# A change to a kernel

A Trainium2 kernel in raw Bass. Each change is traced through the code before it is run; then its result is given, and at the end why.

## The inputs

From the reference program:

~~~python
D_MODEL = 1024
BATCH = 1
SEQ = 512
DEPTH = 2
CTX_LEN = 256
GRID_W = 64
D_MIX = D_MODEL
D_CONV = D_MIX // 2
CONV_WIDTH = 31
H_MLSTM = 4
D_MLSTM = D_MIX - D_CONV
HD_MLSTM = D_MLSTM // H_MLSTM
MLSTM_CHUNK = 64
N_GATES = 4
EVEN_IN = 2 * D_CONV + 4 * D_MLSTM + N_GATES * H_MLSTM
D_POOL = D_MIX // 4
POOL_WINDOWS = (2, 4, 8, 16)
POOL_GROUP = D_POOL // len(POOL_WINDOWS)
HEAD_DIM = 128
N_Q_HEADS = (D_MIX - D_POOL) // HEAD_DIM
N_KV_HEADS = 2
Q_PER_KV = N_Q_HEADS // N_KV_HEADS
D_Q = N_Q_HEADS * HEAD_DIM
D_KV = N_KV_HEADS * HEAD_DIM
ODD_IN = D_POOL + D_Q + 2 * D_KV
Q_BLOCK = 128
ROPE_THETA = 10000.0
D_FF = 256 * ((8 * D_MODEL // 3 + 255) // 256)
FFN_CONV_WIDTH = 3
N_EVEN = (DEPTH + 1) // 2
N_ODD = DEPTH // 2
EPS = 1e-6
ADA_STD = 0.5
kernel_name = 'hybrid_conv_mlstm_pool_gqa_dit_block'
~~~

The reference program's inputs, by name, type and shape:

~~~text
x: float32 [1, 512, 1024]
c: float32 [1, 1024]
ctx: float32 [1, 256, 1024]
c_ctx: float32 [1024]
ada_w: float32 [2, 1024, 6144]
ada_b: float32 [2, 6144]
mix_pre_g: float32 [2, 1024]
mix_post_g: float32 [2, 1024]
ffn_pre_g: float32 [2, 1024]
ffn_post_g: float32 [2, 1024]
ffn_w_in: float32 [2, 1024, 5632]
ffn_conv_w: float32 [2, 3, 2816]
ffn_w_out: float32 [2, 2816, 1024]
even_w_in: float32 [1, 1024, 3088]
even_w_out: float32 [1, 1024, 1024]
conv_dw_w: float32 [1, 31, 512]
conv_ln_g: float32 [1, 512]
conv_ln_b: float32 [1, 512]
mlstm_gate_b: float32 [1, 4, 4]
mlstm_norm_g: float32 [1, 512]
odd_w_in: float32 [1, 1024, 1536]
odd_w_out: float32 [1, 1024, 1024]
pool_w: float32 [1, 4, 64, 64]
pool_scale: float32 [1, 256]
q_norm_g: float32 [1, 128]
k_norm_g: float32 [1, 128]
~~~

## The kernel

This version passes the check below. Parts that the changes do not touch are left out, as marked.

~~~python
from collections import namedtuple
from contextlib import ExitStack
import numpy as np
import concourse.bass as bass
from concourse import mybir
F32 = mybir.dt.float32
F32R = mybir.dt.float32r
ALU = mybir.AluOpType
ACT = mybir.ActivationFunctionType
AX = mybir.AxisListType
P = 128
D = 1024
# ... lines 13 to 15 left out
T = LAT + CTX
NT = T // P
NL = LAT // P
# ... lines 19 to 27 left out
N_Q, N_KV = 6, 2
# ... lines 29 to 41 left out
class Steps:
    def __init__(self, eng, sem):
        self.eng, self.sem, self.count, self.reg, self.per, self.first = eng, sem, 0, None, 0, 0
    def done(self, ins):
        self.count += 1
        ins.then_inc(self.sem, 1)
        return self.value()
    def value(self):
        return self.count if self.reg is None else self.reg * self.per + self.count
    def wait(self, value=None):
        self.eng.wait_ge(self.sem, self.value() if value is None else value)
# ... lines 53 to 120 left out
ITEMS += [("X", h - 1, 0) if q == "X" else ("S", h, q) for h in range(1, HEADS) for q in (0, 1, 2, 3, 4, 5, "X")]
PAIRS = {"out0": (2, 0, 1, 3), "out1": (1, 2, 0, 3)}
def build(nc, a, out):
# ... lines 124 to 126 left out
    with ctx:
        used = {}
        def sem(name):
            if name not in used:
                used[name] = ctx.enter_context(nc.semaphore(name))
            return used[name]
# ... lines 133 to 167 left out
        ADA = at[0]
# ... lines 169 to 238 left out
        ptile = place("ptile", [P, 2, T], offset=A0 + 68480)
        pT = place("pT", [P, 2, T], offset=A0 + 74624)
        q_lo = place("q_lo", [P, 8, LAT], F32R, offset=A0)
        k_lo = place("k_lo", [P, N_KV, T], F32R, offset=A0 + 16384)
        q_hi = [place(f"q_hi{q}", [P, LAT], F32R, offset=W_EDGE + 2048 * q if q < 4 else A0 + 34304 + 2048 * (q - 4))
                for q in range(N_Q)]
        k_hi = place("k_hi", [P, N_KV, T], F32R, offset=ADA + 9216)
        acol = place("acol", [P, 36], offset=ADA)
        arow = place("arow", [P, 24, 4], offset=ADA + 256)
        minus = place("minus", [P, 24], offset=ADA + 640)
        acc = ctx.enter_context(nc.psum_tensor("acc", [P, 2, 2, 2 * 512], F32))
# ... lines 250 to 261 left out
        h_ready, h0_ready = sem("h_ready"), sem("h0_ready")
# ... lines 263 to 367 left out
        def _(sp):
# ... lines 369 to 448 left out
            for l in range(2):
# ... lines 450 to 478 left out
                for g, off, count, chunks in SEGMENTS[l]:
# ... lines 480 to 497 left out
                    elif ahead:
# ... lines 499 to 629 left out
        def token_products(pe, name, lhs, ready, freed=None, amid=None, begun=False):
# ... lines 631 to 634 left out
            for a in range(2):
                if a and t.edge:
                    for j in range(nt):
# ... lines 638 to 640 left out
                        elif j >= 2:
# ... lines 642 to 684 left out
        def _(pe):
# ... lines 686 to 810 left out
            for z, (kind, hd, q) in enumerate(ITEMS):
# ... lines 812 to 820 left out
                elif not z:
# ... lines 822 to 887 left out
            def head_sums(first_tile, end_tile, to):
                for m in range(first_tile, end_tile):
                    pe.wait_ge(sem("asq_ready"), m + 1)
                    tiles, first = (NL, NL * (m % 2)) if m < N_Q else (NT, NT * (m - N_Q))
# ... lines 892 to 907 left out
            def heads_23():
                pe.wait_ge(sem("rot_taken"), 1)
                pe.wait_ge(sem("sums_taken"), 1)
                head_sums(2, 4, bank(own, 0, 1))
                rotated(1, other)
            def heads_45():
                psum_free(pe, U["vin"])
                pe.wait_ge(sem("rot_taken"), 2)
                head_sums(4, 6, bank(other, 0, 0))
                rotated(2, other)
            product(pe, U["in1"] + 2, G["in1"] + 4, h, always, segs=SEGS[LAT], amid=heads_01)
            product(pe, U["in1"] + 3, G["in1"] + 6, h, always, segs=SEGS[LAT], amid=heads_23)
            tile_wait("down02", 2)
            pe.wait_ge(sem("sums_taken"), 2)
            product(pe, U["kin"], G["kin"], h, always, amid=heads_45)
            def scores(n):
                hd, i = divmod(n, NL)
                if n >= 2:
                    pe.wait_ge(sem("score_exp"), n - 1)
                if not i:
                    pe.wait_ge(sem("query_low"), hd + 1)
                    pe.wait_ge(sem("qk_ready"), hd // 3 + 1)
                c = slice(i * P, (i + 1) * P)
                for q, (w, x_) in enumerate(((q_hi[hd][:, c], k_hi), (q_hi[hd][:, c], k_lo), (q_lo[:, 2 + hd, c], k_hi))):
                    for t0, t1 in SEGS[T]:
                        last = nc.tensor.matmul(acc[:, 0, n % 2, t0:t1], w, x_[:, hd // 3, t0:t1], start=(q == 0), stop=(q == 2))
                last.then_inc(sem("score_full"), 1)
            u, n = U["vin"], G["vin"]
            psum_free(pe, u)
            pe.wait_ge(low, n + 6)
            pe.wait_ge(sem("sums_taken"), 3)
            for j in range(NT):
                if j == 2:
                    pe.wait_ge(sem("rot_taken"), 3)
                c = slice((j % 4) * 256, (j % 4) * 256 + 256)
                for k in range(KD):
                    slot = (n + k // 4) % 4
                    for q, (w, x) in enumerate(((w_hi, h_hi), (w_hi, h_lo), (w_lo, h_hi))):
                        last = nc.tensor.matmul(acc[:, u % 2, j // 4, c], x[:, k, j * P:(j + 1) * P], w[:, slot, k % 4, :],
                                                start=(k == 0 and q == 0), stop=(k == KD - 1 and q == 2))
                if j == 3:
                    last.then_inc(sem("v_tiles"), 1)
                if j == NT - 1:
                    last.then_inc(unit_done, 1)
                if j == 0:
                    psum_free(pe, U["att"])
                    pe.wait_ge(sem("pooled"), 1)
                    for m in range(2):
                        last = nc.tensor.matmul(bank(own, m, 0), poolw[:, m, :], pu[:, m, 8:8 + LAT], start=True, stop=True)
                    last.then_inc(sem("pool_full"), 1)
                    pe.wait_ge(sem("rot_taken"), 3)
                    head_sums(N_Q, N_Q + 1, bank(other, 1, 1))
                if j == 1:
                    head_sums(N_Q + 1, N_Q + 2, bank(other, 1, 1))
                    rotated(3, own)
                if j == 3:
                    pe.wait_ge(sem("pool_taken"), 1)
                    pe.wait_ge(sem("rot_taken"), 4)
                    pe.wait_ge(sem("kdiag_ready"), 2)
                    for m in range(2):
                        for t0, t1 in SEGS[T]:
                            last = nc.tensor.matmul(acc[:, own, m, t0:t1], ones[:, :], adiag[:, m, t0:t1], start=True, stop=True)
                    last.then_inc(sem("kb_full"), 1)
                if j == 4:
                    pe.wait_ge(sem("v_taken"), 1)
                    scores(0)
            u = U["att"]
            psum_free(pe, u + 1)
            scores(1)
            def values(n):
                hd, i = divmod(n, NL)
                pe.wait_ge(sem("pT_ready"), n + 1)
                if hd >= 2 and i == 0:
                    pe.wait_ge(h_ready, HEADS + hd - 1)
                c = (hd % 2) * 512 + i * P
                for j in range(NT):
                    last = nc.tensor.matmul(acc[:, 1, 1, c:c + P], v1[:, j, (hd // 3) * HD:(hd // 3 + 1) * HD],
                                            pT[:, n % 2, j * P:(j + 1) * P], start=(j == 0), stop=(j == NT - 1))
                if n < N_Q * NL - 1:
                    last.then_inc(sem("pv_done"), 1)
                else:
                    last.then_inc(unit_done, 2)
            def first_out(n):
                pe.wait_ge(low, G["out1"] + 5)
                pe.wait_ge(h_ready, HEADS + 2)
                for j in (n % 2, n % 2 + 2):
                    last = token_step(pe, "out1", h, 0, 0, j)
# ... lines 995 to 1010 stand in the diff
            values(N_Q * NL - 1)
            token_products(pe, "out1", h, lambda k: pe.wait_ge(h_ready, HEADS + k - 1) if k >= 2 else pe.wait_ge(sem("pool_low"), 1),
                           begun=True)
            ffn(1, "out1", LAT)
        @block.scalar
        def _(act):
            sa = Steps(act, sem("act_step"))
            mods_flat = mods[:, :, :, :, :].rearrange("p l c k s -> p l (c k) s")
            def take_high(n, i=0):
                if n >= N_GRANULES:
                    return
                act.wait_ge(raw_full[n % 2], loaded(n, i))
                dst = w_of(n)[0]
                nc.scalar.activation(dst, raw[:, n % 2], ACT.Copy).then_inc(high, 1)
            def unit_high(n, i=0):
                take_high(n, i)
                take_high(n + 1, i)
            def take_ada(l, u, c, i=0):
                bias = (vec0, vec1)[l]
                nv = len(c.vectors)
                for q in range(4):
                    t = 4 * c.cols + q + 4 * c.per_cols * i
                    at_ = 1008 + nv * q
                    dst = mods_flat[:, l, bass.ds(t, 1), :] if nv == 2 else mods_flat[:, l, bass.ds(t, 1), c.vectors[0]]
                    src = acc[:, u % 2, 0, at_:at_ + nv]
                    last = nc.scalar.activation(dst, src.unsqueeze(1) if nv == 2 else src, ACT.Identity, bias=bias[:, bass.ds(t, 1)])
                last.then_inc(ada_out, 1)
            def x_squares(j, q, dst):
                if q:
                    act.wait_ge(sem("x_square"), q)
                nc.scalar.activation(dst, x[:, j, :], ACT.Square, scale=1.0 / 32, accum_out=xsq[:, j:j + 1]
                                     ).then_inc(sem("x_square"), 1)
                act.wait_ge(sem("x_square"), q + 1)
                nc.scalar.activation(xroot[:, 0, j:j + 1], xsq[:, j:j + 1], ACT.Sqrt, bias=eps[:, 0:1]).then_inc(x_root, 1)
            def tile_half(name, j, l, comp):
                q = TOK[name].chain + j
                s_ = stream(j)
                act.wait_ge(turned, q + 1)
                if j >= 2:
                    act.wait_ge(h_tile, q - 1)
                for k in range(4, KD):
                    last = nc.scalar.activation(tb[j % 2][:, k, :], turned_bank(name, j, k), ACT.Identity,
                                                bias=mods[:, l, comp, k, s_:s_ + 1], scale=mods[:, l, comp + 1, k, s_:s_ + 1])
                last.then_inc(t_other, 1)
            def tile_high(name, j):
                act.wait_ge(t_ready, KD + TOK[name].chain + j + 1)
                act.wait_ge(t_other, TOK[name].chain + j + 1)
                nc.scalar.activation(h_hi[:, :, j * P:(j + 1) * P], tb[j % 2][:, :, :], ACT.Copy).then_inc(t_high, 1)
            def y_squares(name, a, j):
                t = TOK[name]
                if name[:3] == "out":
                    tiles_full(act, name, a, j)
                    src = tile_bank(name, a, j)
                else:
                    tile_taken(act, name, a, j)
                    src = y[:, j, 512 * a:512 * a + 512]
                q = t.squares + a * t.nt + j
                if q:
                    act.wait_ge(y_square, q)
                nc.scalar.activation(junk[:, :], src, ACT.Square, scale=1.0 / 32, accum_out=ysq[:, j, a:a + 1]
                                     ).then_inc(y_square, 1)
            def token_part(name, a):
                t, n = TOK[name], G[name]
                for g in range(t.half):
                    granule_used(act, name, a * t.half + g)
                    take_high(n + a * t.half + g + 4)
            def edge(name, l, comp):
                t, n = TOK[name], G[name]
                nt, half, on = t.nt, t.half, name != "down12"
                behind = 1 if name[:3] == "out" else 2
                for g in range(name == "out0", half - 1):
                    granule_used(act, name, g)
                    take_high(n + g + 4)
                for j in range(nt):
                    y_squares(name, 0, j)
                granule_used(act, name, half - 1)
                take_high(n + half + 3)
                if on:
                    take_high(n + half + 4)
                nc.scalar.activation(mark[:, 5:6], eps[:, 0:1], ACT.Sqrt)
# ... lines 1091 to 1216 left out
            sa.wait()
            sa.done(nc.scalar.activation(rows[0:8, 1, :], rows[0:8, 1, :], ACT.Exp, scale=-1.0))
            sa.wait()
# ... lines 1220 to 1284 left out
            def conv_high(t):
                sa.wait()
# ... lines 1287 to 1377 left out
            def square_heads(first_tile, end_tile):
                for m in range(first_tile, end_tile):
                    if m >= 2:
                        act.wait_ge(sem("asq_used"), m - 1)
                    src, tokens = (inb[:, 2 + m, :], LAT) if m < N_Q else (kT[:, m - N_Q, :], T)
# ... lines 1383 to 1415 left out
            square_heads(N_Q, N_Q + N_KV)
# ... lines 1417 to 1431 left out
            def head_high(hd):
                if hd < N_Q - 1:
                    act.wait_ge(sem("pv_done"), NL * (hd + 1))
# ... lines 1435 to 1438 left out
            for n in range(N_Q * NL):
                hd, i_ = divmod(n, NL)
                act.wait_ge(sem("score_max"), n + 1)
                nc.scalar.activation(arow[:, n, 1:2], arow[:, n, 0:1], ACT.Copy, scale=minus[:, n:n + 1]).then_inc(sem("score_bias"), 1)
                act.wait_ge(sem("score_bias"), n + 1)
                if n >= 2:
                    act.wait_ge(sem("pT_full"), n - 1)
                nc.scalar.activation(ptile[:, n % 2, :], acc[:, 0, n % 2, 0:T], ACT.Exp, bias=arow[:, n, 1:2],
                                     scale=acol[:, n:n + 1], accum_out=arow[:, n, 2:3]).then_inc(sem("score_exp"), 1)
# ... lines 1448 to 1452 left out
                elif n == 1:
# ... lines 1454 to 1456 left out
            head_high(N_Q - 1)
# ... lines 1458 to 1460 left out
        def _(dve):
# ... lines 1462 to 1465 left out
            def ada_sums(c, of, i=0, first=0, end=KD):
# ... lines 1467 to 1469 left out
                for k in range(first, end):
                    if k % 2 == 0:
                        dve.wait_ge(ada_full[k // 2], 16 * (seq + 1) + 16 * c.per_seq * i)
                    for e, x_ in enumerate(c.vectors):
# ... lines 1474 to 1476 left out
                        else:
                            if k % 2 == 0:
                                dve.wait_ge(ada_used, used(k - 1))
                            else:
                                sd.wait(sd.value() - (nv - 1))
# ... lines 1482 to 1503 left out
            def x_normed(j, q):
                dve.wait_ge(x_root, q + 1)
                sd.done(nc.vector.reciprocal(xroot[:, 1, j:j + 1], xroot[:, 0, j:j + 1]))
                sd.wait()
# ... lines 1508 to 1522 left out
            def summed(name, g, a, j):
# ... lines 1524 to 1531 left out
                elif g:
# ... lines 1533 to 1569 left out
            def edge(name, l, comp, rows_in):
# ... lines 1571 to 1601 left out
                def added(j):
# ... lines 1603 to 1608 left out
                    sd.done(nc.vector.reciprocal(yroot[:, 1, j:j + 1], yroot[:, 0, j:j + 1]))
                    sd.wait()
# ... lines 1611 to 1618 left out
                def last_added(j):
# ... lines 1620 to 1635 left out
                    sd.done(nc.vector.reciprocal(yroot[:, 1, j:j + 1], yroot[:, 0, j:j + 1]))
                    sd.wait()
# ... lines 1638 to 1701 left out
            def ada_1_sums(e):
                o = 2 + e
                dve.wait_ge(ada0_in[o], 16)
                for k in range(KD):
                    for x_ in range(2):
# ... lines 1707 to 1709 left out
                        else:
                            sd.wait(sd.value() - 1)
# ... lines 1712 to 1716 left out
            def first_mods(p):
# ... lines 1718 to 1721 left out
                elif p == 1:
# ... lines 1723 to 1731 left out
                else:
                    sd.done(ins)
                    sd.wait()
# ... lines 1735 to 1774 left out
            def conv_pair(t, lows):
                dve.wait_ge(sem("sig_used"), t // 2 + 1)
                sd.wait()
                for w in range(TAPS):
# ... lines 1779 to 1782 left out
                    for t_ in (t, t + 1):
# ... lines 1784 to 1787 left out
                        else:
                            sd.wait(sd.value() - 1)
                            sd.done(nc.vector.scalar_tensor_tensor(dst, src, tap, dst, ALU.mult, ALU.add))
                sd.wait()
# ... lines 1792 to 1803 left out
            sd.wait()
            def scan(dst, src, op, other):
                sd.done(nc.vector.tensor_tensor_scan(dst[0][:, con], src[0][:, con], src[0][:, con], 0.0, op, other))
                back = sd.done(nc.vector.tensor_tensor_scan(dst[1][:, ::-1], src[1][:, ::-1], src[1][:, ::-1], 0.0, op, other))
                sd.wait(back)
                sd.done(nc.vector.tensor_tensor_scan(dst[0][:, lat], src[0][:, lat], src[0][:, lat],
                                                     dst[0][:, T - 1:T], op, other))
                sd.wait()
# ... lines 1812 to 1815 left out
            sd.wait()
# ... lines 1817 to 1819 left out
            sd.wait()
# ... lines 1821 to 1833 left out
            for t in range(1, 4):
                sd.wait()
# ... lines 1836 to 1842 left out
            def conv_inverse(c):
                dve.wait_ge(sem("ln_rooted"), 1)
                sd.done(nc.vector.reciprocal(ln_root[:, c:c + 256], ln_root[:, c:c + 256]))
            def conv_normed(t):
                sd.wait()
# ... lines 1848 to 1857 left out
            def head_low(hd):
                dve.wait_ge(sem("mix_high"), hd + 1)
                vt(h_lo[:, 4 + hd, :], merged[hd][:, :], h_hi[:, 4 + hd, :].bitcast(F32), ALU.subtract).then_inc(h_ready, 1)
# ... lines 1861 to 1876 left out
            def forward_sums(hd):
# ... lines 1878 to 1888 left out
                sd.wait()
# ... lines 1890 to 1892 left out
                sd.wait()
                sd.done(nc.vector.reciprocal(den[:, 1], den[:, 1]))
                sd.wait()
# ... lines 1896 to 1907 left out
            def head_inverse(hd):
                dve.wait_ge(sem("hss_ready"), hd + 1)
                sd.done(nc.vector.tensor_scalar(hss[:, 1, :], hss[:, 0, :], 1.0 / HD, EPS, ALU.mult, ALU.add))
                sd.wait()
                nc.vector.reciprocal(hss[:, 1, :], hss[:, 1, :]).then_inc(sem("hss_recip"), 1)
# ... lines 1913 to 1923 left out
            for z, (kind, hd, q) in enumerate(ITEMS):
                dve.wait_ge(sem("slot_full"), z + 1)
                if kind == "X":
# ... lines 1927 to 1937 left out
                if q == 1 and hd >= 2:
                    head_low(hd - 2)
# ... lines 1940 to 1954 left out
            head_low(last - 1)
# ... lines 1956 to 1970 left out
            head_low(last)
# ... lines 1972 to 1977 left out
            def ffn(l, tokens):
# ... lines 1979 to 1982 left out
                for g, off, count, chunks in SEGMENTS[l]:
                    tile, pair = sum(FFN_GROUPS[:g]) + 2 * off, FT // 2 * l + sum(FFN_GROUPS[:g]) // 2 + off
                    with turns(dve, count) as i:
# ... lines 1986 to 1994 left out
                        for w in range(3):
                            for m in range(2):
                                c = ffn_cw[:, l, bass.ds(2 * i + (w * FT + tile + m), 1)]
                                if w:
                                    sd.wait(sd.value() - 1)
# ... lines 2000 to 2040 left out
            sd.wait()
            psum_read(dve, U["in1"])
            sd.done(nc.vector.tensor_copy(pu[:, :, 8:8 + LAT], inb[:, 0:2, :]))
            sd.wait()
            sd.done(vt(ps2[:, :, 1:PW], pu[:, :, 0:PW - 1], pu[:, :, 1:PW], ALU.add))
            sd.wait()
# ... lines 2047 to 2053 left out
            def rotary(v, s_, m):
                dve.wait_ge(sem("rot_full"), v + 1)
                if not m and v:
                    dve.wait_ge(sem("query_turned"), 2 * v)
                x_ = inb[:, 2 + 2 * v + m, :] if v < 3 else kT[:, m, 0:LAT]
                g = vec1[:, 82 + v // 3:83 + v // 3]
                ins = vt(rt1[:, m, :], bank(s_, m, 1), rope[:, 1, :], ALU.mult)
                sd.done(nc.vector.scalar_tensor_tensor(x_, x_, g, rope[:, 0, :], ALU.mult, ALU.mult))
                if m:
                    ins.then_inc(sem("rot_taken"), 1)
                    dve.wait_ge(sem("rot_taken"), v + 1)
                else:
                    ins.then_inc(sem("rot_half"), 1)
                    dve.wait_ge(sem("rot_half"), v + 1)
                sd.wait()
                ins = vt(x_, x_, rt1[:, m, :], ALU.add)
                if v < 3:
                    ins.then_inc(sem("query_turned"), 1)
                else:
                    sd.done(ins)
            def query_low(q):
                dve.wait_ge(sem("query_high"), q + 1)
                vt(q_lo[:, 2 + q, :], inb[:, 2 + q, :], q_hi[q][:, :].bitcast(F32), ALU.subtract).then_inc(sem("query_low"), 1)
            def queries_low(v):
                query_low(2 * v)
                query_low(2 * v + 1)
            def key_low(m):
                dve.wait_ge(sem("keys_high"), m + 1)
                vt(k_lo[:, m, :], kT[:, m, :], k_hi[:, m, :].bitcast(F32), ALU.subtract).then_inc(sem("qk_ready"), 1)
            dve.wait_ge(sem("tab_in"), 16 * 6)
            head_means(1, bank(other, 0, 1), slice(0, 8))
            rotary(0, own, 0)
            rotary(0, own, 1)
            unit_low(n + 8)
            sd.wait()
            sd.done(vt(ps2[0:64, 0, c8], ps2[0:64, 0, c8], icnt[0:64, 0, :], ALU.mult))
            sd.done(vt(ps2[64:128, 0, c8], ps4[64:128, 0, c8], icnt[64:128, 0, :], ALU.mult))
            sd.done(vt(ps2[:, 1, 4:PW - 3], ps4[:, 1, 2:PW - 5], ps4[:, 1, 6:PW - 1], ALU.add))
            head_means(2, bank(own, 0, 1), slice(8, 16))
            rotary(1, other, 0)
            rotary(1, other, 1)
            unit_low(n + 10)
            queries_low(0)
            sd.wait()
            sd.done(vt(ps4[:, 1, c8], ps2[:, 1, 4:4 + LAT], ps2[:, 1, 12:12 + LAT], ALU.add))
            sd.wait()
            sd.done(vt(ps4[64:128, 1, c8], ps4[64:128, 1, c8], icnt[64:128, 1, :], ALU.mult))
            sd.done(vt(ps4[0:64, 1, c8], ps2[0:64, 1, c8], icnt[0:64, 1, :], ALU.mult))
            sd.wait()
            vt(pu[:, 0, c8], ps2[:, 0, c8], pu[:, 0, c8], ALU.subtract)
            vt(pu[:, 1, c8], ps4[:, 1, c8], pu[:, 1, c8], ALU.subtract).then_inc(sem("pooled"), 1)
            head_means(3, bank(other, 0, 0), slice(16, 24))
            rotary(2, other, 0)
            rotary(2, other, 1)
            queries_low(1)
            dve.wait_ge(sem("pool_full"), 1)
            for m in range(2):
                last = nc.vector.tensor_scalar(ps2[:, m, 0:LAT], bank(own, m, 0), vec1[:, 80 + m:81 + m], None, ALU.mult)
            last.then_inc(sem("pool_taken"), 1)
            queries_low(2)
            head_means(4, bank(other, 1, 1), slice(NL * N_Q, 36))
            dve.wait_ge(sem("sums_taken"), 4)
            nc.vector.reciprocal(acol[:, :], acol[:, :]).then_inc(recip, 1)
            rotary(3, own, 0)
            dve.wait_ge(root, 1)
            for m in range(2):
                c = NL * N_Q + NT * m
                vt(adiag[:, m, :].rearrange("p (j t) -> p j t", t=P), ident[:, :].unsqueeze(1).to_broadcast([P, NT, P]),
                   acol[:, c:c + NT].unsqueeze(2).to_broadcast([P, NT, P]), ALU.mult).then_inc(
                       sem("kdiag_ready"), 1)
            rotary(3, own, 1)
            sd.done(nc.vector.tensor_scalar(kT[:, :, LAT:T], kT[:, :, LAT:T], vec1[:, 83:84], None, ALU.mult))
            sd.done(nc.vector.tensor_scalar(minus[:, :], acol[:, 0:NL * N_Q], -scale, None, ALU.mult))
            sd.done(nc.vector.tensor_scalar(acol[:, 0:NL * N_Q], acol[:, 0:NL * N_Q], scale, None, ALU.mult))
            unit_low(n + 12)
            sd.wait()
            dve.wait_ge(sem("kb_full"), 1)
            for m in range(N_KV):
                vt(kT[:, m, :], kT[:, m, :], acc[:, own, m, 0:T], ALU.mult).then_inc(sem("keys_scaled"), 1)
            key_low(0)
            key_low(1)
            def head_low(hd):
                dve.wait_ge(sem("o_high"), hd + 1)
# ... lines 2137 to 2159 stand in the diff
            head_low(N_Q - 1)
            dve.wait_ge(h_ready, HEADS + N_Q)
            nc.vector.tensor_copy(mark[:, 7:8], ident[:, 0:1]).then_inc(set_free[0], 1)
            nc.vector.tensor_copy(mark[:, 8:9], ident[:, 0:1]).then_inc(set_free[1], 1)
            edge("out1", 1, 3, 80)
            ffn(1, LAT)
            edge("down12", 1, 0, 96)
        @block.gpsimd
        def _(pool):
            nc.gpsimd.memset(mark[:, 9:10], 0.0).then_inc(low, 4)
            nc.gpsimd.memset(mark[:, 10:11], 0.0).then_inc(ada_used, 4)
            pool.wait_ge(h0_ready, KD)
            for first, end in ((0, U_LAT), (U_LAT + LAT, U_CTX), (U_CTX + CTX, U_LEN)):
                ins = nc.gpsimd.memset(conv_u[:, :, first:end], 0.0)
            ins.then_inc(sem("conv_zero"), 1)
            pool.wait_ge(unit_done, U["turned"] + 1)
            pool.wait_ge(sem("m_out"), 32)
            nc.gpsimd.memset(v_tok[:, :, :, HD:VW], 1.0).then_inc(sem("v_ones"), 1)
            for kind, hd, q in ITEMS:
                if kind == "S":
                    s_tile = ORDER[q]
                    for e, (d, t0, t1) in STEPS[q]:
                        if t0 <= s_tile * P < t1:
                            pool.wait_ge(sem("e_ready"), 16 * hd + e + 1)
                            block_ = probs[e % 4][:, s_tile * P - t0:s_tile * P - t0 + P]
                            sign = -1 if d else 1
                            nc.gpsimd.affine_select(out=block_, in_=block_, compare_op=ALU.is_ge, fill=0.0, base=0,
                                                    pattern=[[sign, P]], channel_multiplier=-sign).then_inc(sem("e_masked"), 1)
_INS = ("x", "c", "ctx", "c_ctx", "ada_w", "ada_b", "mix_pre_g", "mix_post_g", "ffn_pre_g", "ffn_post_g", "ffn_w_in",
        "ffn_conv_w", "ffn_w_out", "even_w_in", "even_w_out", "conv_dw_w", "conv_ln_g", "conv_ln_b", "mlstm_gate_b",
        "mlstm_norm_g", "odd_w_in", "odd_w_out", "pool_w", "pool_scale", "q_norm_g", "k_norm_g")
def constants():
    freq = HD // 4
    inv = (10000.0 ** (-np.arange(freq, dtype=np.float32) / np.float32(freq))).astype(np.float32)
    t = np.arange(LAT)
    row, col = (t // 64).astype(np.float32), (t % 64).astype(np.float32)
    angle = np.concatenate([row[:, None] * inv, col[:, None] * inv], axis=-1).astype(np.float32)
    of_pair = np.arange(HD) // 2
    rope = np.stack([np.cos(angle)[:, of_pair].T, np.sin(angle)[:, of_pair].T]).astype(np.float32)
    rotate = np.zeros((P, P), np.float32)
    even = np.arange(0, P, 2)
    rotate[even + 1, even] = -1.0
    rotate[even, even + 1] = 1.0
    count = np.zeros((2, P, LAT), np.float32)
    for g, w in enumerate(WINDOWS):
        n = np.clip(t + w // 2, 0, LAT) - np.clip(t - w // 2, 0, LAT)
        count[g // 2, 64 * (g % 2):64 * (g % 2) + 64] = 1.0 / n
    return {"identity": np.eye(P, dtype=np.float32), "rope": rope, "rotate": rotate, "pool_count": count}
def kernel(**inputs):
    import concourse.bacc as bacc
    from concourse.bass_utils import run_bass_kernel_spmd
    nc = bacc.Bacc("TRN2", target_bir_lowering=False, num_devices=1, dynamic_dma_scratch_size=1024)
    arrays, a = {}, {}
    for name, x in [(n, inputs[n]) for n in _INS] + list(constants().items()):
        x = np.ascontiguousarray(x)
        arrays[f"in_{name}"] = x
        a[name] = nc.dram_tensor(f"in_{name}", x.shape, mybir.dt.from_np(x.dtype), kind="ExternalInput").ap()
    out = nc.dram_tensor("out_x", (1, LAT, D), F32, kind="ExternalOutput").ap()
    build(nc, a, out)
    r = run_bass_kernel_spmd(nc, [arrays], core_ids=[0])
    return r.results[0]["out_x"]
~~~

## The check

Each version is built for the chip and then run in the instruction-level simulator with its race detector on. The run must end, and the outputs must be finite and agree with the reference within bounds. A version can fail by a data race, a semaphore race, a deadlock, NaN or inf, wrong values, a read of memory that it has not written, or a refusal by the build. The simulator fills memory that was never written with NaN and refuses most reads of bytes that still belong to an earlier tile.

## Change 1, to the kernel above

~~~diff
--- before.py
+++ after.py
@@ -995,16 +995,16 @@
                 if n == N_Q * NL - 1:
                     last.then_inc(part_used, 1)
             for n in range(N_Q * NL):
+                if n + 2 < N_Q * NL:
+                    scores(n + 2)
+                elif n == N_Q * NL - 2:
+                    first_out(n)
                 pe.wait_ge(sem("pn_ready"), n + 1)
                 if n >= 1:
                     pe.wait_ge(sem("pT_ready"), n)
                 for j in range(NT):
                     last = transpose(acc[:, 1, 0, j * P:(j + 1) * P], ptile[:, n % 2, j * P:(j + 1) * P])
                 last.then_inc(sem("pT_full"), 1)
-                if n + 2 < N_Q * NL:
-                    scores(n + 2)
-                elif n == N_Q * NL - 2:
-                    first_out(n)
                 if n:
                     values(n - 1)
             first_out(N_Q * NL - 1)
@@ -2137,23 +2137,28 @@
                 c = (hd % 2) * 512
                 vt(h_lo[:, 2 + hd, 0:LAT], acc[:, 1, 1, c:c + 512], h_hi[:, 2 + hd, 0:LAT].bitcast(F32), ALU.subtract
                    ).then_inc(h_ready, 1)
-            for n in range(N_Q * NL + 1):
-                if n < N_Q * NL:
-                    dve.wait_ge(sem("score_full"), n + 1)
-                    nc.vector.reduce_max(arow[:, n, 0:1], acc[:, 0, n % 2, 0:T], AX.X).then_inc(sem("score_max"), 1)
-                if n >= 1:
-                    dve.wait_ge(sem("pT_full"), n)
-                    if n >= 3:
-                        dve.wait_ge(sem("pv_done"), n - 2)
-                    nc.vector.tensor_copy(pT[:, (n - 1) % 2, :], acc[:, 1, 0, 0:T]).then_inc(sem("pT_ready"), 1)
-                if n < N_Q * NL:
-                    dve.wait_ge(sem("score_exp"), n + 1)
-                    sd.done(nc.vector.reciprocal(arow[:, n, 3:4], arow[:, n, 2:3]))
-                    sd.wait()
-                    nc.vector.tensor_scalar(ptile[:, n % 2, :], ptile[:, n % 2, :], arow[:, n, 3:4], None, ALU.mult
-                                            ).then_inc(sem("pn_ready"), 1)
-                    if n % NL == 3 and n > NL:
-                        head_low(n // NL - 1)
+            def maximum(n):
+                dve.wait_ge(sem("score_full"), n + 1)
+                nc.vector.reduce_max(arow[:, n, 0:1], acc[:, 0, n % 2, 0:T], AX.X).then_inc(sem("score_max"), 1)
+            def take_turned(n):
+                dve.wait_ge(sem("pT_full"), n + 1)
+                if n >= 2:
+                    dve.wait_ge(sem("pv_done"), n - 1)
+                nc.vector.tensor_copy(pT[:, n % 2, :], acc[:, 1, 0, 0:T]).then_inc(sem("pT_ready"), 1)
+            maximum(0)
+            for n in range(N_Q * NL):
+                dve.wait_ge(sem("score_exp"), n + 1)
+                sd.done(nc.vector.reciprocal(arow[:, n, 3:4], arow[:, n, 2:3]))
+                if n + 1 < N_Q * NL:
+                    maximum(n + 1)
+                if n:
+                    take_turned(n - 1)
+                sd.wait()
+                nc.vector.tensor_scalar(ptile[:, n % 2, :], ptile[:, n % 2, :], arow[:, n, 3:4], None, ALU.mult
+                                        ).then_inc(sem("pn_ready"), 1)
+                if n % NL == 3 and n > NL:
+                    head_low(n // NL - 1)
+            take_turned(N_Q * NL - 1)
             dve.wait_ge(sem("pool_high"), 1)
             vt(h_lo[:, 0:2, 0:LAT], ps2[:, :, 0:LAT], h_hi[:, 0:2, 0:LAT].bitcast(F32), ALU.subtract).then_inc(sem("pool_low"), 1)
             unit_low(G["vin"] + 4)
~~~

### Trace

1. The hunks in order.
- PE loop over `n` in 0..23 (`N_Q * NL` = 24): `scores(n + 2)`, or at n = 22 `first_out(22)`, moves from after the six transposes to the top of the trip, ahead of the waits on `pn_ready` and `pT_ready`. Score PSUM is `acc[:, 0, n % 2]`, transposes use `acc[:, 1, 0]`, values use `acc[:, 1, 1]`.
- DVE loop: the row maximum of tile n+1 (`score_full`, `score_max`, `arow[:, n, 0:1]`) now follows the reciprocal of tile n. `take_turned(n-1)` (`pT_full`, `pv_done`, `pT`, `pT_ready`) comes between that and the scaling of tile n (`pn_ready`). `maximum(0)` precedes the loop and `take_turned(23)` follows it.
- No buffer, shape or instruction kind is new. Only positions and index names change.

2. DVE counts. `take_turned(m)` waits `pT_full >= m + 1` and, for m >= 2, `pv_done >= m - 1`. Old trip n had m = n-1, with `pT_full >= n` and `pv_done >= n - 2` from n = 3. These are the same numbers. `pT[:, m % 2]` was last read by `values(m - 2)`, whose increment is number m-1. The slot is free.

3. Reciprocal to scaling. The reciprocal goes through `sd.done`, and `sd.wait()` still stands before `tensor_scalar`. `maximum` and `take_turned` add nothing to `sd`, so the waited value is the reciprocal's own. The Trainium skill's VectorE page says the DRAIN does not make a same-engine read-after-write safe; this semaphore wait does.

4. Deadlock, first trips. PE has issued scores 0 and 1. DVE: `maximum(0)`; ACT: exp(0), `score_exp` = 1. PE trip 0: `scores(2)` needs `score_exp >= 1` and goes. DVE trip 0: reciprocal, `maximum(1)` with `score_full >= 2`, scaling, `pn_ready` = 1. PE transposes 0, `pT_full` = 1. DVE trip 1: exp(1) done, `maximum(2)` needs `score_full >= 3` (given), `take_turned(0)` needs `pT_full >= 1` (given), scaling, `pn_ready` = 2. PE trip 1: `scores(3)` needs `score_exp >= 2`, then `pn_ready >= 2`, `pT_ready >= 1`, transposes, `values(0)`. It moves.

5. Deadlock, middle trip 10. DVE: `score_exp >= 11`; exp(10) needs `score_max >= 11` (DVE trip 9) and `pT_full >= 9` (PE trip 8). `maximum(11)` needs `score_full >= 12`, from `scores(11)` at the top of PE trip 9, which needs `score_exp >= 10`. `take_turned(9)` needs `pT_full >= 10` (PE trip 9, fed by `pn_ready` 10 and `pT_ready` 9 from DVE trip 9) and `pv_done >= 8` (`values(7)`, PE trip 8). Every dependency points to an earlier trip, so there is no cycle here.

6. Heads. `head_low(0)` runs in DVE trip 7 and waits `o_high`; the one printed wait of `head_high(0)` is `pv_done >= 4`, that is `values(3)` in PE trip 4. Its call inside the ACT loop is left out. `values(8)` waits `h_ready >= HEADS + 1`, fed by trip 7. `take_turned(6)` already came before `head_low(0)` in that trip. No block shows.

7. Last trips. PE trip 23: `pn_ready >= 24`, `pT_ready >= 23`, transposes, `values(22)`, `first_out(23)`, `values(23)` on `pT_ready >= 24`, given by `take_turned(23)` after the loop. That call needs `pT_full` 24 and `pv_done` 22. All arrive.

8. Does `scores(n + 2)` overwrite score PSUM still being read? It carries its own wait, `score_exp >= n + 1`, so exp(n) is complete, and exp(n) itself waited `score_max >= n + 1`. Both readers of `acc[:, 0, n % 2]` are done. `maximum(n+1)` reads the other pair of banks. The moved `scores` is ordered.

9. `acc[:, 1, 0]`: transposes(n) wait `pT_ready >= n`, so `take_turned(n-1)` has read the previous tile. `ptile[:, n % 2]` is rewritten by exp(n+2) only after `pT_full >= n + 1`. Closed by those two waits.

10. Is the other moved call, `first_out(22)`, guarded in the same way? Its printed waits are `pe.wait_ge(low, G["out1"] + 5)` and `pe.wait_ge(h_ready, HEADS + 2)`, followed by `token_step` for j = 0 and 2. The second is met by `head_low(1)` in DVE trip 11. The first concerns weight granules. Neither names `score_exp` or `pn_ready`.

11. Which banks does it write? The `token_step` mapping is left out, but the bank budget narrows it. `acc` fills all eight banks: four for scores, two for transposes, two for values. Before the change `first_out(22)` ran after transposes(22) and before any wait for their copy, so `acc[:, 1, 0]` was live. In `acc[:, 1, 1]` head 5 was accumulating in one bank and head 4 was still unread by `head_low(4)` (trip 23). `acc[:, 0, 1]` held scores 23, possibly unread. Only `acc[:, 0, 0]`, where scores 22 had been, was free. The pairing `(n % 2, n % 2 + 2)` fits: tiles 0 and 2 go in the two banks of half 0.

12. What protected `acc[:, 0, 0]` before? In trip 22, `pe.wait_ge(sem("pn_ready"), n + 1)` is `pn_ready >= 23`, meaning scaling 22 is done. Scaling 22 follows DVE's `score_exp >= 23`, hence exp(22). The old call stood behind that wait; the new one stands in front of it.

13. What does PE know at the new place? From trip 21: `score_exp >= 22` (exp 21), `pn_ready >= 22`, `pT_ready >= 21`. DVE issued `maximum(22)` before the scaling that gave `pn_ready` 22. exp(22) needs `score_max >= 23` and `pT_full >= 21`, so it can start about then, but no semaphore seen by PE reports its end. ACT may still be reading `acc[:, 0, 0, 0:T]` when the out1 matmuls start writing there. In simulated time the copy, scaling and PE work of trip 21 may let exp(22) finish first; that is timing, not order.

14. Does `first_out(23)` have the same hole? No. It stands after the loop, behind `pn_ready >= 24`, so exp(23) has finished.

15. Could a hidden line close it? A wait inside `token_step` could, but the printed code gives `first_out` its own waits and depended on `pn_ready` for score PSUM. The Trainium skill's PSUM page says a TensorE write and a ScalarE read on one bank and quadrant at once raise an error, so the access needs a semaphore.

16. Weighing: counts, slots and progress hold, and the moved `scores` keeps its guard. `first_out(22)` loses the only printed wait that orders it after exp(22). The race detector should be first to report, a PE write against an ACT read of `acc[:, 0, 0]`. Wrong values would need the out1 matmuls to write before exp(22) has finished reading. The remaining doubt is the unseen body of `token_step`.

Verdict before the run: it fails with a data race (chance of passing: 12 in 100).

### Result

The version failed with a data race.

~~~text
PsumBankConflict: PSUM bank conflict (core 0): PE WRITE(acc) and the earlier Activation READ(acc) both use PSUM bank 0, partitions 0-31, and nothing orders them: the earlier instruction is Activation instruction #650 and engine PE is only synchronized with Activation instructions through #648.
Prior Instruction I-9625 : ACT Activation wait:S[pT_full]>=21 out=[dt.float32@ptile_139_set:[[1536, 128], [1, 768]], dt.float32@arow_151_set+90:[[96, 128], [1, 1]]] in=[dt.float32@acc_set:[[4096, 128], [1, 768]], dt.float32@arow_151_set+89:[[96, 128], [1, 1]], dt.float32@acol_150_set+22:[[36, 128], [1, 1]], 0] func=ActivationFunctionType.Exp  update:S[score_exp]++1
Current Instruction I-6720 :  PE Matmult wait:S[h_ready]>=6 out=[dt.float32@acc_set:[[4096, 128], [1, 512]]] in=[dt.float32r@w_hi_53_set:[[4096, 128], [1, 512]], dt.float32r@h_hi_50_set+1536:[[6144, 128], [1, 128]]] start_tensor_calc=True stop_tensor_calc=False tile_size=(128, 128) tile_position=(0, 0) 
~~~

## Trying a fix

Steps 11 to 13 found it. The earlier Activation READ has `pT_full` >= 21, `acol`+22 and `arow`+89: exp(22), instruction #650. The PE WRITE, with `h_ready` >= 6, is `first_out(22)` in bank 0; PE is synchronized only through #648. A wait for `score_exp` 23 is missing.

~~~diff
--- before.py
+++ after.py
@@ -999,4 +999,5 @@
                     scores(n + 2)
                 elif n == N_Q * NL - 2:
+                    pe.wait_ge(sem("score_exp"), n + 1)
                     first_out(n)
                 pe.wait_ge(sem("pn_ready"), n + 1)
~~~

`score_exp` >= 23 counts exp(22), which itself follows `maximum(22)` through `score_max`, so both readers of `acc[:, 0, 0]` finish before the out1 matmuls. exp(22) needs `pT_full` >= 21 from PE trip 20 and `score_max` 23 from DVE trip 21, neither behind the new wait, so no cycle appears. `first_out(23)` already follows `pn_ready` 24. The remaining risk is a later fault in left-out out1 lines, which the stop at bank 0 could have hidden; it looks small. Chance of passing: 93 in 100.

The patched version passed the check.

The pass confirms that the wait on `score_exp` orders `first_out(22)` and that no other checked fault stood behind the conflict; the patched version was not run on a chip. It cures the fault. Both moved calls stay ahead of the `pn_ready` wait, and only the overlap of these out1 matmuls with exp(22) is given up.

## Why change 1 failed

The message and the Trainium skill's PSUM page decide the case: accesses by two engines to one bank and quadrant must be ordered. Before the change, `pn_ready >= 23` gave that order, because scaling 22 follows the DVE wait `score_exp >= 23`.

On a chip (not run) an overlap in time raises `PSUM_COLLISION` and can give wrong data; an early `start=True` write could also replace scores that are still to be read.

The trace in hindsight. Steps 12 and 13 decided it, and both hold.

Step 11 inferred the target banks from the bank budget, because `token_step` is left out, and step 15 left a hidden wait open. The result settles both for bank 0: the write lands there and nothing orders it. Tile 2's bank is not named in the message. Step 6 rested partly on the left-out call of `head_high(0)`; the failing run stopped at the conflict, but the patched version passed, so that doubt closes too.

To carry over. When a call that reuses a PSUM bank is moved ahead of a wait, list everything that wait implied transitively, and check that the call is still ordered after the last accesses of the bank by other engines. A sibling call moved with it may carry its own guard while this one does not.
